# A change to a kernel

A Trainium2 kernel in raw Bass. Each change is traced through the code before it is run; then its result is given, and at the end why.

## The inputs

From the reference program:

~~~python
D_MODEL = 1024
BATCH = 1
SEQ = 256
DEPTH = 1
N_MEM = 256
N_HEADS_A = 8
HEAD_DIM_A = 64
WIDTH_A = N_HEADS_A * HEAD_DIM_A
DILATED_PATTERNS = ((128, 1), (512, 4), (2048, 16))
N_HEADS_B = 8
QK_NOPE_DIM = 64
QK_ROPE_DIM = 32
V_DIM_B = 64
WIDTH_B = N_HEADS_B * V_DIM_B
Q_LORA_RANK = 256
KV_LORA_RANK = 128
ROPE_THETA = 10000.0
MIX_WIDTH = WIDTH_A + WIDTH_B
IN_PROJ_WIDTH = 3 * WIDTH_A + Q_LORA_RANK + KV_LORA_RANK + QK_ROPE_DIM
NUM_BUCKETS = 32
MAX_DISTANCE = 1024
N_HEADS_MEM = 4
HEAD_DIM_MEM = D_MODEL // N_HEADS_MEM
N_EXPERTS = 32
TOP_K = 4
D_EXPERT = D_MODEL
SWIGLU_LIMIT = 7.0
SWIGLU_ALPHA = 1.702
EXPERT_BLOCK = 256
Q_BLOCK = 128
EPS = 1e-6
NEG_INF = -1e30
kernel_name = "hybrid_dilated_mla_moe_encoder"
_drawn_inputs = setup_inputs
def setup_inputs(seed: int = 0) -> dict:
    key = jax.random.key(seed)
    ks = jax.random.split(key, 32)
    f32 = jnp.float32
    L = DEPTH
    def nrm(k, shape, scale):
        return jax.random.normal(k, shape, f32) * scale
    def gain(k, shape):
        return 1.0 + 0.05 * jax.random.normal(k, shape, f32)
    x = nrm(ks[0], (BATCH, SEQ, D_MODEL), 1.0)
    mem = nrm(ks[1], (BATCH, N_MEM, D_MODEL), 1.0)
    positions = (jnp.arange(SEQ, dtype=jnp.int32)[None, :]
                 + jax.random.randint(ks[2], (BATCH, 1), 0, 1024, dtype=jnp.int32))
    return {
        "x": x,
        "mem": mem,
        "positions": positions,
        "g_mix": gain(ks[3], (L, D_MODEL)),
        "w_in": nrm(ks[4], (L, D_MODEL, IN_PROJ_WIDTH), D_MODEL ** -0.5),
        "g_q_a": gain(ks[5], (L, Q_LORA_RANK)),
        "w_q_b": nrm(ks[6], (L, Q_LORA_RANK, N_HEADS_B * (QK_NOPE_DIM + QK_ROPE_DIM)), Q_LORA_RANK ** -0.5),
        "g_kv_a": gain(ks[7], (L, KV_LORA_RANK)),
        "w_kv_b": nrm(ks[8], (L, KV_LORA_RANK, N_HEADS_B * (QK_NOPE_DIM + V_DIM_B)), KV_LORA_RANK ** -0.5),
        "rel_bias": nrm(ks[9], (NUM_BUCKETS, N_HEADS_A), 0.5),
        "g_out_a": gain(ks[10], (L, WIDTH_A)),
        "g_out_b": gain(ks[11], (L, WIDTH_B)),
        "w_o": nrm(ks[12], (L, MIX_WIDTH, D_MODEL), MIX_WIDTH ** -0.5),
        "g_xattn": gain(ks[13], (L, D_MODEL)),
        "g_mem": gain(ks[14], (L, D_MODEL)),
        "w_mq": nrm(ks[15], (L, D_MODEL, D_MODEL), D_MODEL ** -0.5),
        "w_mkv": nrm(ks[16], (L, D_MODEL, 2 * D_MODEL), D_MODEL ** -0.5),
        "w_mo": nrm(ks[17], (L, D_MODEL, D_MODEL), D_MODEL ** -0.5),
        "g_moe": gain(ks[18], (L, D_MODEL)),
        "w_router": nrm(ks[19], (L, D_MODEL, N_EXPERTS), D_MODEL ** -0.5),
        "b_router": nrm(ks[20], (L, N_EXPERTS), 0.01),
        "w_gate_up": nrm(ks[21], (L, N_EXPERTS, D_MODEL, 2 * D_EXPERT), D_MODEL ** -0.5),
        "b_gate_up": nrm(ks[22], (L, N_EXPERTS, 2 * D_EXPERT), 0.02),
        "w_down": nrm(ks[23], (L, N_EXPERTS, D_EXPERT, D_MODEL), D_EXPERT ** -0.5),
        "b_down": nrm(ks[24], (L, N_EXPERTS, D_MODEL), 0.02),
        "g_final": gain(ks[25], (D_MODEL,)),
    }
def setup_inputs(seed=0):
    import zlib
    import numpy as np
    out = dict(_drawn_inputs(seed))
    spreads = {}
    factors = {'g_xattn': 3.959, 'g_mem': 2.746, 'b_gate_up': 6.829, 'b_down': 7.861, 'b_router': 3.597}
    for name, (base, spread) in spreads.items():
        noise = np.random.default_rng([zlib.crc32(name.encode()), seed]).standard_normal(out[name].shape)
        drawn = base * np.exp(spread * noise) if base else spread * noise
        out[name] = __import__('jax').numpy.asarray(drawn.astype(out[name].dtype))
    for name, factor in factors.items():
        out[name] = (out[name] * factor).astype(out[name].dtype)
    return out
~~~

## The kernel

This version passes the check below. Parts that the changes do not touch are left out, as marked.

~~~python
import concourse.bass as bass
from concourse import mybir
from contextlib import ExitStack
import numpy as np
P = 128
D = 1024
SEQ = 256
TT = SEQ // P
KC = D // P
HEADS, DH = 8, 64
WA = HEADS * DH
QL, KVL = 256, 128
ROPE, NOPE = 32, 64
DQB = NOPE + ROPE
ZW = 3 * WA + QL + KVL + ROPE
ZN = ZW // 4
MH, MDH = 4, 256
NB = 32
NE, TOPK = 32, 4
BLK = 64
NOVF = SEQ * TOPK // BLK
NARROW, SMALL = NE - 1, 32
# ... lines 23 to 38 left out
LIMIT, ALPHA = 7.0, 1.702
# ... lines 40 to 44 left out
C_ID = 0
# ... lines 46 to 53 left out
G_MIX, G_X, G_MEM, G_MOE, G_OUT, G_QA, G_KVA = 0, 8, 16, 24, 32, 40, 42
# ... lines 55 to 73 left out
def encoder_kernel(nc, x, xT, mem, memT, pos, pos_col, posk, consts, log_counts, w_in, w_q_b, w_kv_b, rel_cur, rel_prev, w_o,
# ... lines 75 to 82 left out
    with ctx:
        def sb(name, cols, dt=f32):
            return ctx.enter_context(nc.sbuf_tensor(name, [P, cols], dt))
# ... lines 86 to 127 left out
        ident = cst[:, C_ID:C_ID + P]
        def win(k, lo=0, n=ZW):
# ... lines 130 to 157 left out
        xgT = gate_s = col_area(0, 512)
        hT = sig_s = col_area(512, 512)
# ... lines 160 to 166 left out
        up_s = h_s = extra_area(0, 512)
# ... lines 168 to 176 left out
        pick = spl(turn_area(1323, TT * BLK), TT)
        bsel = turn_area(1451, BLK // 2).bitcast(bf16)
# ... lines 179 to 192 left out
        quad = ctx.enter_context(nc.psum_tensor("quad", [P, 2048], f32))
        bank = [quad[:, 512 * i:512 * (i + 1)] for i in range(4)]
# ... lines 195 to 197 left out
        names = """
# ... lines 199 to 208 left out
            xg_copied xgT_mm mask_ready rank_mm gate_in gate_e gates_ready gtT_mm gtT_ready counts_ready
            chunks_used parts_used gathered xg_ready scattered hid_mm hid_ready out_copied gsel_mm gsel_ready
            pick_ready bsel_ready gtok_ready gate_ready sig_ready up_ready gu_ready hmid_ready bgu_ready
            y_done f_sq f_scaled fin_pool fin_act fin_ready
        """.split()
        S = {n: ctx.enter_context(nc.semaphore(n)) for n in names}
# ... lines 215 to 269 left out
        block = ctx.enter_context(nc.Block())
        @block.sync
# ... lines 272 to 393 left out
        @block.scalar
        def _(act):
# ... lines 396 to 421 left out
            def mem_columns(k):
# ... lines 423 to 426 left out
                act.activation(nT[:, k, :], memT_flat[:, k * SEQ:(k + 1) * SEQ], ACT.Copy,
                               scale=gain[:, G_MEM + k:G_MEM + k + 1]).then_inc(S["mT_ready"], 1)
# ... lines 429 to 432 left out
            for i in range(0, 8, 2):
                act.wait_ge(S["z_mm"], i + 1)
                act.activation(z[:, i // 4, (i % 4) * ZN:(i % 4 + 1) * ZN], bank[i][:, 0:ZN], ACT.Copy,
                               scale=stats_of["x"][3][:, i // 4:i // 4 + 1]).then_inc(S["z_act"], 1)
# ... lines 437 to 450 left out
            def mem_values_out(j, b):
                act.wait_ge(S["v_mm"], j + 1)
                t, n = divmod(j, 2)
                act.activation(v_mem[:, t, n * 512:(n + 1) * 512], bank[b][:, :], ACT.Copy,
                               scale=stats_of["mem"][3][:, t:t + 1]).then_inc(S["v_ready"], 1)
# ... lines 456 to 458 left out
            for j in range(4):
                act.wait_ge(S["qb_mm"], j + 1)
                t, n = divmod(j, 2)
                act.activation(qb[:, t, n * 384:(n + 1) * 384], bank[j][:, 0:384], ACT.Copy,
                               scale=stats_of["z"][3][:, t:t + 1]).then_inc(S["qb_ready"], 1)
            for j in range(2):
                act.wait_ge(S["aT_mm"], j + 1)
                act.activation(qT_a[:, 2 * j:2 * j + 2, :], spl(bank[j][:, :], 2), ACT.Copy,
                               scale=-DH ** -0.5).then_inc(S["qTa_ready"], 1)
# ... lines 468 to 472 left out
            for j in range(4):
                act.wait_ge(S["q96_mm"], j + 1)
                act.activation(qT96[0:DQB, 2 * j:2 * j + 2, :], spl(bank[j][0:DQB, :], 2), ACT.Copy,
                               scale=DQB ** -0.5).then_inc(S["q96_ready"], 1)
# ... lines 477 to 479 left out
            def exponentials(c):
# ... lines 481 to 483 left out
                for g in range(2):
                    for t in range(TT):
                        u = 4 * c + 2 * g + t
                        src = score[c % NSET][:, g, t, :] if c < 4 else score_banks[:, c % 2, g, t, :]
                        ins = act.activation(score[c % NSET][:, g, t, :], src, ACT.Exp, bias=nmax[:, u:u + 1],
                                             scale=-1.0 if c < 4 else 1.0, accum_out=den[:, u:u + 1])
# ... lines 490 to 495 left out
            def pair_out(c):
                act.wait_ge(S["pv_mm"], c + 1)
                o = bank[PV_BANKS[c]][:, 0:SEQ]
                act.activation(oT[:, c, :], o, ACT.Copy, scale=gain[:, G_OUT + c:G_OUT + c + 1]).then_inc(S["oT_ready"], 1)
# ... lines 500 to 520 left out
            for j in range(4):
                act.wait_ge(S["qm_mm"], j + 1)
                act.activation(qT_m[:, 2 * j:2 * j + 2, :], spl(bank[4 + j][:, :], 2), ACT.Copy,
                               scale=MDH ** -0.5).then_inc(S["qm_ready"], 1)
            def mem_transposed(v):
                act.wait_ge(S["pmT_mm"], v + 1)
                if v >= 2:
                    act.wait_ge(S["om_mm"], v - 1)
                act.activation(probT_m[:, v % 2, :, :], spl(bank[2 + v % 2][:, :], 2), ACT.Copy).then_inc(S["pmT_ready"], 1)
            def mem_out(v):
                act.wait_ge(S["om_mm"], v + 1)
                act.activation(oT_m[:, 2 * v:2 * v + 2, :], spl(bank[4 + v % 2][:, :], 2), ACT.Copy).then_inc(S["om_ready"], 1)
            act.wait_ge(S["rs_ready"], SCALES["h"])
            for u in range(MH * TT):
                act.wait_ge(S["mmax_ready"], u + 1)
                if u >= NL:
                    act.wait_ge(S["pmT_mm"], (u - NL) // TT + 1)
                act.activation(prob_m[:, u % NL, :], bank[(0, 1, 6, 7)[u % 4]][:, 0:SEQ], ACT.Exp, bias=nm8[:, u:u + 1],
                               scale=stats_of["h"][3][:, u % TT:u % TT + 1],
                               accum_out=dn8[:, u:u + 1]).then_inc(S["em_ready"], 1)
                if u % TT == 1 and u >= 3:
                    mem_transposed(u // TT - 1)
                if u == 7:
                    mem_out(0)
            mem_transposed(MH - 1)
            for v in range(1, MH):
                mem_out(v)
            fetch_table(2, ACT.Sqrt)
            def piece_squared(j):
                t, lo, n = PIECES[j]
                act.wait_ge(S["h2_ready"], j + 1)
                act.activation(bank[PIECE_BANKS[j]][:, 0:n], h[:, t, lo:lo + n], ACT.Square, scale=D ** -0.5,
                               accum_out=piece_sum[j]).then_inc(S["h2_sq"], 1)
            def token_root(t):
                act.wait_ge(S["ms_ready"], MEANS["h2"] + t)
                act.activation(stats_of["h2"][2][:, t:t + 1], stats_of["h2"][1][:, t:t + 1], ACT.Sqrt).then_inc(S["root_ready"], 1)
            for j in range(3):
                piece_squared(j)
            token_root(0)
            for j in range(3, 5):
                piece_squared(j)
            token_root(1)
            def gathered_copy(w):
                act.wait_ge(S["gathered"], w + 2)
                act.activation(xg_s, bank[2][:, :], ACT.Copy).then_inc(S["xg_copied"], 1)
            for t in range(TT):
                act.wait_ge(S["gate_in"], t + 1)
                act.activation(eg[:, t, :], top[:, t, 0:TOPK], ACT.Exp, bias=nmax0[:, t:t + 1],
                               accum_out=esum[:, t:t + 1])
                act.activation(ex[:, t, :], lg[:, t, :], ACT.Exp, bias=nmax0[:, t:t + 1]).then_inc(S["gate_e"], 1)
            for i in range(2):
                act.wait_ge(S["gathered"], i + 1)
                act.activation(xg_s[:, 256 * i:256 * (i + 1)], bank[2 + i][:, 0:256], ACT.Copy).then_inc(S["xg_copied"], 1)
            act.wait_ge(S["gtT_mm"], 1)
            act.activation(gT, bank[4][0:NE, 0:SEQ], ACT.Copy).then_inc(S["gtT_ready"], 1)
            act.wait_ge(S["gtT_ready"], 1)
            act.wait_ge(S["xg_ready"], 2)
            act.wait_ge(S["gsel_ready"], 1)
            for t in range(TT):
                for n in range(2):
                    ins = act.activation(bank[4 + 2 * t + n][:, :], h[:, t, n * 512:(n + 1) * 512], ACT.Copy)
            ins.then_inc(S["out_copied"], 1)
            act.wait_ge(S["counts_ready"], 2)
            items = act.value_load(items_i[0:1, :], min_val=NE, max_val=NITEM - 1)
# ... lines 585 to 595 stand in the diff
                act.activation(gsel, bank[2][:, 0:TT * P], ACT.Copy).then_inc(S["gsel_ready"], 1)
                act.wait_ge(S["chunks_used"], w * NCH + NCH)
                for i in range(2):
                    act.activation(o_s[:, 256 * i:256 * (i + 1)], bank[3][:, 256 * i:256 * (i + 1)],
                                   ACT.Copy).then_inc(S["out_copied"], 1)
# ... lines 601 to 611 stand in the diff
            act.activation(spare[:, 0:512], bank[4][:, :], ACT.Square, scale=D ** -0.5,
                           accum_out=ss[:, 0:1]).then_inc(S["f_sq"], 1)
            act.wait_ge(S["y_done"], 2)
            act.activation(col_area(0, D), y_banks[:, D:2 * D], ACT.Square, scale=D ** -0.5,
                           accum_out=ss[:, 2:3]).then_inc(S["f_sq"], 1)
            root("f", 2)
            for n, gained in ((0, "f_scaled"), (1, "fin_pool")):
                act.wait_ge(S[gained], 2 - n)
                if n == 0:
                    act.wait_ge(S["rs_ready"], SCALES["f"])
                act.activation(h[:, 0, n * 512:(n + 1) * 512], h[:, 0, n * 512:(n + 1) * 512], ACT.Copy,
                               scale=rs[:, 0:1]).then_inc(S["fin_act"], 1)
        @block.gpsimd
        def _(pool):
            pool.wait_ge(S["mem_row_out"], 1)
            for j in range(4):
                pool.wait_ge(S["kT_ready"], j + 1)
                pool.tensor_tensor(kT_mem[:, 2 * j:2 * j + 2, :], kT_mem[:, 2 * j:2 * j + 2, :],
                                   over(mem_row.unsqueeze(1), [P, 2, SEQ]), ALU.mult).then_inc(S["kT_scaled"], 1)
                if j == 2:
                    pool.wait_ge(S["bias_ev"], 8)
                    add_counts(pool, 0, 0)
            pool.wait_ge(S["bias_ev"], 16)
            add_counts(pool, 0, 1)
            pool.wait_ge(S["bias_ev"], 24)
            add_counts(pool, 1, 0)
            for c in range(NPAIR):
                if c % 4:
                    pool.wait_ge(S["osq_ready"], c + 1)
                    if c % 4 > 1:
                        pool.wait_ge(S["oss_pool"], sums_through(c - 1))
                    pool.tensor_tensor(square_sum[:, c // 4, :], square_sum[:, c // 4, :], square_s[:, c % 2, :],
                                       ALU.add).then_inc(S["oss_pool"], 1)
            pool.wait_ge(S["wm_mm"], 5)
            pool.memset(o_s, 0.0)
            pool.memset(gsel, 0.0).then_inc(S["gsel_ready"], 1)
            pool.wait_ge(S["ld_wr"], 32)
            pool.wait_ge(S["f_scaled"], 1)
            pool.tensor_tensor(h[:, 0, 512:D], h[:, 0, 512:D], g_row[:, 512:D], ALU.mult).then_inc(S["fin_pool"], 1)
        @block.vector
        def _(dve):
            links = [0]
            def link(ins):
                links[0] += 1
                ins.then_inc(S["vec_chain"], 1)
                dve.wait_ge(S["vec_chain"], links[0])
            def mean_square(of, n, width):
                ss, ms = stats_of[of][0][:, 0:n], stats_of[of][1][:, 0:n]
                dve.tensor_scalar(ms, ss, 1.0 / width, EPS, ALU.mult, ALU.add).then_inc(S["ms_ready"], 1)
            def refine(of, n):
                ms, y0, rs = (a[:, 0:n] for a in stats_of[of][1:4])
                nw = nwt[:, 0:n]
                dve.wait_ge(S["root_ready"], MEANS[of])
                link(dve.reciprocal(y0, y0))
                link(dve.tensor_tensor(nw, ms, y0, ALU.mult))
                link(dve.scalar_tensor_tensor(nw, nw, -0.5, y0, ALU.mult, ALU.mult))
                if of in SCALES:
                    dve.scalar_tensor_tensor(rs, nw, 1.5, y0, ALU.add, ALU.mult).then_inc(S["rs_ready"], 1)
                    dve.wait_ge(S["rs_ready"], SCALES[of])
                else:
                    link(dve.scalar_tensor_tensor(rs, nw, 1.5, y0, ALU.add, ALU.mult))
                return rs
# ... lines 674 to 703 left out
            link(dve.tensor_scalar(cnt_t, ang, float(1 / (2 * np.pi)), magic, ALU.mult, ALU.add))
            link(dve.tensor_scalar(cnt_t, cnt_t, -magic, None, ALU.add))
# ... lines 706 to 708 left out
            for c in (c1, c2, c3):
                link(dve.scalar_tensor_tensor(ang, cnt_t, -c, ang, ALU.mult, ALU.add))
# ... lines 711 to 713 left out
            dve.tensor_scalar(red, red, -1.0, float(np.pi / 2), ALU.mult, ALU.add).then_inc(S["trig_in"], 1)
# ... lines 715 to 742 left out
            dve.tensor_scalar(ms[:, 0:2], ss[:, 0:2], 1.0 / QL, EPS, ALU.mult, ALU.add)
            dve.tensor_scalar(ms[:, 2:4], ss[:, 2:4], 1.0 / KVL, EPS, ALU.mult, ALU.add).then_inc(S["ms_ready"], 1)
# ... lines 745 to 757 left out
            def rotary_key(t):
# ... lines 759 to 762 left out
                link(dve.tensor_tensor(kd[:, :, NOPE + half:DQB], over(tm[2], full), over(tm[3], full), ALU.add))
            def rotary_query(t):
# ... lines 765 to 767 left out
                dve.tensor_tensor(b, tm[2], tm[3], ALU.add).then_inc(S["rope_ready"], 1)
# ... lines 769 to 785 left out
            def bias_out(f):
# ... lines 787 to 789 left out
                dve.tensor_reduce(bias[:, t, :, k0:k0 + 16].rearrange("p h k -> p k h"),
                                  bank[f % 4][:, 0:384].rearrange("p (k h s) -> p k h s", k=16, s=3), X,
                                  ALU.add).then_inc(S["bias_ev"], 1)
# ... lines 793 to 798 left out
            def score_minima(c):
# ... lines 800 to 804 left out
                for g in range(2):
                    for t in range(TT):
                        u = 4 * c + 2 * g + t
                        ins = dve.tensor_tensor_reduce(score[c % NSET][:, g, t, :], score_banks[:, c % 2, g, t, :],
                                                       bias[:, t, 2 * c + g, :], 1.0, 3.0e38, ALU.add, ALU.min,
# ... lines 810 to 836 left out
            dve.tensor_scalar(stats_of["o"][1], bank[7][:, 0:4], 1.0 / WA, EPS, ALU.mult, ALU.add).then_inc(S["ms_ready"], 1)
# ... lines 838 to 844 left out
            for i, j in enumerate(WO_ORDER):
# ... lines 846 to 855 left out
                dve.scalar_tensor_tensor(hs, bank[WO_BANKS[j]][:, :], rs[:, 2 * t + g:2 * t + g + 1], hs,
                                         ALU.mult, ALU.add).then_inc(S["h_ready"], 1)
# ... lines 858 to 881 left out
            def residual(j):
# ... lines 883 to 885 left out
                dve.tensor_tensor(hs, bank[PIECE_BANKS[j]][:, 0:n], hs, ALU.add).then_inc(S["h2_ready"], 1)
# ... lines 887 to 892 left out
            def partial_mean(j, i):
                ss = piece_sum
                dve.wait_ge(S["h2_sq"], 4)
                link(dve.scalar_tensor_tensor(ss[i], ss[j], EPS, ss[i], ALU.add, ALU.add))
            def token_rs(t):
# ... lines 898 to 900 left out
                if t == 0:
                    dve.scalar_tensor_tensor(ms[:, 0:1], piece_sum[0], EPS, piece_sum[2], ALU.add,
                                             ALU.add).then_inc(S["ms_ready"], 1)
                else:
                    dve.tensor_tensor(ms[:, 1:2], piece_sum[3], piece_sum[4], ALU.add).then_inc(S["ms_ready"], 1)
# ... lines 906 to 908 left out
                link(dve.tensor_scalar(nw, nw, -0.5, 1.5, ALU.mult, ALU.add))
                dve.tensor_tensor(rs[:, t:t + 1], nw, y0[:, t:t + 1], ALU.mult).then_inc(S["rs_ready"], 1)
                dve.wait_ge(S["rs_ready"], SCALES["h2"] + t)
            def top_experts(t):
                dve.wait_ge(S["rt_mm"], t + 1)
                link(dve.scalar_tensor_tensor(lg[:, t, :], bank[t][:, 0:NE], stats_of["h2"][3][:, t:t + 1], brow, ALU.mult,
                                              ALU.add))
# ... lines 916 to 921 left out
                dve.tensor_scalar(nmax0[:, t:t + 1], top[:, t, 0:1], -1.0, None, ALU.mult).then_inc(S["gate_in"], 1)
                link(dve.tensor_scalar(unset[:, t, :], mask_bf[:, t, :], BIG, -BIG, ALU.mult, ALU.add))
            def places(t):
                dve.wait_ge(S["rank_mm"], t + 1)
                link(dve.tensor_tensor(place_e[:, t, :], bank[(7, 4)[t]][:, 0:NE], unset[:, t, :], ALU.add))
            def choose(e, off, tiles=range(TT)):
                for t in tiles:
                    dve.tensor_scalar(pick[:, t, :], cst[:, bass.ds(off + C_IOTA, BLK)], place_e[:, t, bass.ds(e, 1)],
                                      stats_of["h2"][3][:, t:t + 1], ALU.is_equal, ALU.mult).then_inc(S["pick_ready"], 1)
            def choose_bias(e):
                dve.tensor_copy(bsel[0:96, :], over(cst[0:96, bass.ds(e + C_MOD, 1)], [96, BLK])).then_inc(S["bsel_ready"], 1)
            def columns_out(src, c, n):
                halves = gain[:, G_MOE:G_MOE + KC].rearrange("p (n c) -> p c n", n=2)[:, c:c + n, :]
                cols = [a[:, c * P:(c + n) * P].rearrange("p (c n s) -> p c n s", c=n, n=2) for a in (xgT, src)]
                dve.tensor_tensor(cols[0], cols[1], over(halves.unsqueeze(3), [P, n, 2, BLK]), ALU.mult).then_inc(S["xg_ready"], 1)
# ... lines 937 to 959 left out
            cnt = bank[4][:, NE:2 * NE]
            link(dve.tensor_scalar(extra, cnt, float(BLK), None, ALU.is_gt))
            for m in range(2, SEQ // BLK):
                link(dve.scalar_tensor_tensor(extra, cnt, float(m * BLK), extra, ALU.is_gt, ALU.add))
            dve.tensor_copy(last_cnt, cnt[:, NARROW:NE])
            dve.tensor_copy(last0_i, extra[:, 0:1])
            dve.tensor_scalar(first_i, extra[:, 0:1], 1.0, None, ALU.add).then_inc(S["counts_ready"], 1)
            dve.wait_ge(S["gate_e"], 2)
            link(dve.reciprocal(ersum, esum))
            for t in range(TT):
                dve.scalar_tensor_tensor(gates_e[:, t, :], ex[:, t, :], ersum[:, t:t + 1], mask_bf[:, t, :], ALU.mult,
                                         ALU.mult).then_inc(S["gates_ready"], 1)
            dve.wait_ge(S["xgT_mm"], 1)
            columns_out(bank[2][:, 256:512], 0, 2)
            dve.wait_ge(S["xgT_mm"], 2)
            columns_out(bank[3], 2, 2)
            own = extra[:, NARROW:NE]
            link(dve.tensor_scalar(own, last_cnt, 1.0 / SMALL, -0.5 - 0.5 / SMALL, ALU.mult, ALU.add))
            link(dve.tensor_scalar(own, own, magic, None, ALU.add))
            link(dve.tensor_scalar(own, own, -magic, 0.0, ALU.add, ALU.max))
            link(dve.tensor_reduce(total_f, extra, X, ALU.add))
            dve.tensor_scalar(items_i, total_f, float(NE), None, ALU.add).then_inc(S["counts_ready"], 1)
            link(dve.tensor_scalar(cum, extra, 1.0, None, ALU.add))
            a, b = cum, cum2
            for s in (1, 2, 4, 8, 16):
                dve.tensor_copy(b[:, 0:s], a[:, 0:s])
                link(dve.tensor_tensor(b[:, s:NE], a[:, s:NE], a[:, 0:NE - s], ALU.add))
                a, b = b, a
            ends = a
            dve.tensor_copy(end_i, ends)
            dve.tensor_scalar(last_i, ends, -1.0, None, ALU.add).then_inc(S["ends_ready"], 1)
            item = cst[:, C_ITEM:C_ITEM + NITEM]
            def item_table(lo, n):
                full, it, part = [P, n, NE], item[:, lo:lo + n], ge_ends[:, 0:n, :]
                eid, beg = eid_f[:, lo:lo + n], beg_f[:, lo:lo + n]
                link(dve.tensor_tensor(part, over(it.unsqueeze(2), full), over(ends.unsqueeze(1), full), ALU.is_ge))
                link(dve.tensor_reduce(eid, part, X, ALU.add))
                link(dve.tensor_tensor(part, part, over(ends.unsqueeze(1), full), ALU.mult))
                link(dve.tensor_reduce(beg, part, X, ALU.max))
                dve.tensor_scalar(eid_i[:, lo:lo + n], eid, float(NE - 1), None, ALU.min)
                link(dve.tensor_tensor(beg, it, beg, ALU.subtract))
                rows = rows_f[:, 0:n]
                link(dve.tensor_scalar(rows, eid, float(NARROW), 1.0, ALU.is_lt, ALU.add))
                link(dve.scalar_tensor_tensor(off_i[:, lo:lo + n], beg, float(SMALL), rows, ALU.mult, ALU.mult))
            def place_gates(w, block):
                copies = P // block
                e_now = dve.value_load(eid_i[0:1, bass.ds(w, 1)], min_val=0, max_val=NE - 1)
                off_now = dve.value_load(off_i[0:1, bass.ds(w, 1)], min_val=0, max_val=SEQ - block)
                for t in range(TT):
                    ins = dve.tensor_scalar(gtok[:, t, :].rearrange("p (n s) -> p n s", n=copies),
                                            over(cst[:, bass.ds(off_now + C_IOTA, block)].unsqueeze(1), [P, copies, block]),
                                            place_e[:, t, bass.ds(e_now, 1)], gates_e[:, t, bass.ds(e_now, 1)], ALU.is_equal,
                                            ALU.mult)
                ins.then_inc(S["gtok_ready"], 1)
            def choose_next(w):
                nxt = w + 1
                e_nxt = dve.value_load(eid_i[0:1, bass.ds(nxt, 1)], min_val=0, max_val=NE - 1)
                off_nxt = dve.value_load(off_i[0:1, bass.ds(nxt, 1)], min_val=0, max_val=SEQ - SMALL)
                dve.wait_ge(S["gathered"], w + 2)
                choose(e_nxt, off_nxt)
                dve.wait_ge(S["chunks_used"], w * NCH + 1)
                choose_bias(e_nxt)
# ... lines 1022 to 1037 stand in the diff
                gathered_out(w + 1)
                place_gates(w, block)
            item_table(0, 4)
            dve.wait_ge(S["counts_ready"], 2)
            items = dve.value_load(items_i[0:1, :], min_val=NE, max_val=NITEM - 1)
            whole_item(0)
            dve.wait_ge(S["gsel_mm"], 1)
            for lo, n in ((4, 12), (16, 16), (32, 16), (48, 4)):
                item_table(lo, n)
            wide = dve.value_load(end_i[0:1, NARROW - 1:NARROW], min_val=NARROW, max_val=NITEM - 1)
            with dve.Fori(1, wide) as w:
                whole_item(w)
            with dve.Fori(wide, items) as w:
                whole_item(w, SMALL)
            ss, ms, y0, rs = stats_of["f"]
            def out_scaled(t, n):
                dve.scalar_tensor_tensor(h[:, t, n * 512:(n + 1) * 512], bank[4 + 2 * t + n][:, :], rs[:, t:t + 1],
                                         g_row[:, n * 512:(n + 1) * 512], ALU.mult, ALU.mult).then_inc(S["fin_ready"], 1)
            ss4 = ss[:, 0:4].rearrange("p (t n) -> p t n", n=2)
            dve.memset(ss[:, 3:4], 0.0)
            dve.wait_ge(S["ld_wr"], 32)
            dve.wait_ge(S["y_done"], 1)
            link(dve.tensor_copy(h[:, 0, 512:D], bank[5][:, :]))
            dve.tensor_tensor_reduce(spare[:, 512:D], h[:, 0, 512:D], bank[5][:, :], 1.0 / D, 0.0, ALU.mult, ALU.add,
                                     ss[:, 1:2]).then_inc(S["f_scaled"], 1)
            dve.wait_ge(S["f_sq"], 1)
            dve.tensor_tensor(h[:, 0, 0:512], bank[4][:, :], g_row[:, 0:512], ALU.mult).then_inc(S["f_scaled"], 1)
            dve.wait_ge(S["f_scaled"], 2)
            dve.wait_ge(S["f_sq"], 2)
            dve.scalar_tensor_tensor(ms[:, 0:2], ss4[:, :, 0], EPS, ss4[:, :, 1], ALU.add, ALU.add).then_inc(S["ms_ready"], 1)
            rs = refine("f", 2)
            out_scaled(1, 0)
            out_scaled(1, 1)
        @block.tensor
        def _(pe):
            mm = pe.matmul
            pe.wait_ge(S["warm_ready"], 1)
            for i in range(9):
                mm(bank[7][:, :], warm[:, 0:P], warm[:, :], start=True, stop=True)
            for k in range(KC):
                pe.wait_ge(S["xT_ready"], k + 1)
                pe.wait_ge(ld_eighth[k], 16)
                for t, n in ([(t, n) for n in range(4) for t in range(TT)] if k == 0 else
                             [(t, n) for t in range(TT) for n in range(4)]):
                    if k == 0 and (t, n) == (0, 2):
                        pe.wait_ge(S["ld_half"], 16)
                    ins = mm(bank[4 * t + n][:, 0:ZN], nT[:, k, t * P:(t + 1) * P], win(k, n * ZN, ZN),
                             start=(k == 0), stop=(k == KC - 1))
                    if k == KC - 1:
                        ins.then_inc(S["z_mm"], 1)
                    elif (t, n) == (TT - 1, 3):
                        ins.then_inc(S["xT_used"], 1)
            pe.wait_ge(S["ld_cst"], 32)
            def latent_columns():
                pe.wait_ge(S["z_act"], 4)
                pe.wait_ge(S["z_vec"], 4)
                for c in range(3):
                    for t in range(TT):
                        ins = pe.transpose(bank[6 + c // 2][:, c % 2 * SEQ + t * P:c % 2 * SEQ + (t + 1) * P],
                                           z[:, t, 3 * WA + c * P:3 * WA + (c + 1) * P], ident)
                ins.then_inc(S["zT_mm"], 1)
            def memory_row():
                pe.wait_ge(S["mem_rs"], 1)
                for t in range(TT):
                    ins = mm(bank[0][:, t * P:(t + 1) * P], over(stats_of["mem"][3][:, t:t + 1], [P, P]), ident,
# ... lines 1103 to 1140 left out
            for c in range(8):
                if c % 2 == 0:
                    pe.wait_ge(S["qb_ready"], c // 2 + 1)
                for t in range(TT):
                    ins = pe.transpose(bank[c // 2][:, c % 2 * SEQ + t * P:c % 2 * SEQ + (t + 1) * P],
                                       z[:, t, c * P:(c + 1) * P], ident)
# ... lines 1147 to 1184 left out
            for src, first, done in ((qb, 0, S["q96_mm"]), (k96, 4, S["k96_mm"])):
# ... lines 1186 to 1188 left out
                for j in range(4):
                    if not first:
                        pe.wait_ge(S["bias_ev"], 29 + j)
                    for hd in (2 * j, 2 * j + 1):
                        for t in range(TT):
                            ins = pe.transpose(bank[first + j][0:DQB, hd % 2 * SEQ + t * P:hd % 2 * SEQ + (t + 1) * P],
                                               src[:, t, hd * DQB:(hd + 1) * DQB], ident)
# ... lines 1196 to 1211 left out
            def probs_transposed(c):
# ... lines 1213 to 1216 left out
                for g in range(2):
                    for t in range(TT):
                        for m in range(TT):
                            ins = pe.transpose(bank[4 + g][:, m * SEQ + t * P:m * SEQ + (t + 1) * P],
                                               score[c % NSET][:, g, t, m * P:(m + 1) * P], ident)
# ... lines 1222 to 1250 left out
            def mixed_columns(t, b):
                pe.wait_ge(S["h_ready"], 3 * t + 4 + b)
                for j in range(4):
                    c = 4 * b + j
                    ins = pe.transpose(bank[2 * t + b][:, j * P:(j + 1) * P], h[:, t, c * P:(c + 1) * P], ident)
# ... lines 1256 to 1331 left out
            def mem_probs(hd):
# ... lines 1333 to 1335 left out
                for t in range(TT):
                    for m in range(TT):
                        ins = pe.transpose(bank[2 + hd % 2][:, m * SEQ + t * P:m * SEQ + (t + 1) * P],
                                           prob_m[:, (2 * hd + t) % NL, m * P:(m + 1) * P], ident)
# ... lines 1340 to 1376 left out
            def columns(i):
                t, lo, n = PIECES[i]
                pe.wait_ge(S["h2_ready"], i + 1)
                for c in range(n // P):
                    ins = pe.transpose(bank[COLUMN_BANKS[i]][:, c * P:(c + 1) * P], h[:, t, lo + c * P:lo + (c + 1) * P], ident)
# ... lines 1382 to 1409 left out
            def first_gather(t, i):
                for n in range(2):
                    lo = n * 512 + i * 256
                    ins = mm(bank[2 + i][n * BLK:(n + 1) * BLK, 0:256], pick[:, t, :], h[:, t, lo:lo + 256],
# ... lines 1414 to 1426 left out
            mm(bank[4][:, 0:NE], ones_bf[:, :], mask_bf[:, 0, :], start=True, stop=False)
            mm(bank[4][:, 0:NE], up_bf[:, :], mask_bf[:, 1, :], start=False, stop=True)
            mm(bank[4][:, NE:2 * NE], ones_bf[:, :], mask_bf[:, 0, :], start=True, stop=False)
            mm(bank[4][:, NE:2 * NE], ones_bf[:, :], mask_bf[:, 1, :], start=False, stop=True).then_inc(S["rank_mm"], 1)
            def gather():
                for t in range(TT):
                    for n in range(2):
                        ins = mm(bank[2][n * BLK:(n + 1) * BLK, :], pick[:, t, :], h[:, t, n * 512:(n + 1) * 512],
                                 start=(t == 0), stop=(t == TT - 1))
                ins.then_inc(S["gathered"], 1)
            def gathered_columns(w):
                pe.wait_ge(S["xg_copied"], w + 2)
                for c in range(4):
                    ins = pe.transpose(bank[3][:, c * P:(c + 1) * P], xg_s[:, c * P:(c + 1) * P], ident)
                ins.then_inc(S["xgT_mm"], 1)
            def scatter():
                for t in range(TT):
                    for n in range(2):
                        lo = n * BLK
                        ins = mm(bank[4 + 2 * t + n][:, :], gsel[lo:lo + BLK, t * P:(t + 1) * P], o_s[lo:lo + BLK, :],
                                 start=False, stop=False, skip_group_check=True)
                return ins
            def last_scatter(t, i):
                a, b = 256 * i, 256 * (i + 1)
                for n in range(2):
                    lo = n * BLK
                    ins = mm(bank[4 + 2 * t + n][:, a:b], gsel[lo:lo + BLK, t * P:(t + 1) * P], o_s[lo:lo + BLK, a:b],
                             start=False, stop=True, skip_group_check=True)
                return ins
            def hidden_rows(n, block):
                b, lo = divmod(n * block, P)
                return bank[b][lo:lo + block, :]
            def biases(w, block=BLK):
                pe.wait_ge(S["bsel_ready"], w + 1)
                for n in range(4):
                    mm(hidden_rows(n, block), bsel[0:96, 0:block], bgu[0:96, n * 512:(n + 1) * 512], start=True, stop=False)
            def chunk_in(j):
                if pair_second(j):
                    j -= 1
                if j not in ld_tail:
                    pe.wait_ge(ld_slot[j % NSLOT], 16 * (loads_before(j) + pieces(j)))
            def quarter_in(j, q):
                if j in ld_tail:
                    pe.wait_ge(ld_tail[j][q], 32)
            def item(w, j, block=BLK):
                pe.wait_ge(S["xg_ready"], w + 1)
                for k in range(KC):
                    if k == 2:
                        pe.wait_ge(S["xg_ready"], w + 2)
                    if k % ROWS == 0:
                        chunk_in(j + k // ROWS)
                    for n in range(4):
                        if n % 2 == 0:
                            quarter_in(j + k // ROWS, k % ROWS * 2 + n // 2)
                        lo = k % 4 * P + k // 4 * BLK
                        ins = mm(hidden_rows(n, block), xgT[:, lo:lo + block],
                                 up_rows(j, k)[:, n * 512:(n + 1) * 512], start=False, stop=(k == KC - 1))
                        if j < LEAD * NCH and n % 2 and 2 * (k % ROWS) + n // 2 < 3:
                            ins.then_inc(S["parts_used"], 1)
                    if k % ROWS == ROWS - 1:
                        ins.then_inc(S["chunks_used"], 1)
                    if block == SMALL:
# ... lines 1489 to 1501 stand in the diff
                pe.wait_ge(S["out_copied"], w * 2 + 1)
                gather()
                scatter().then_inc(S["scattered"], 1)
                gathered_columns(w + 1)
            def between(w, k):
                if k == 1:
                    pe.wait_ge(S["gsel_ready"], w + 1)
                    pe.wait_ge(S["pick_ready"], w * TT + 2 * TT)
                    gather()
                if k == 3:
                    pe.wait_ge(S["out_copied"], w * 2 + 1)
                    scatter().then_inc(S["scattered"], 1)
                if k == 5:
# ... lines 1515 to 1520 stand in the diff
                        pe.wait_ge(S["gtok_ready"], w + 1)
                        for t in range(TT):
                            ins = pe.transpose(bank[2][:, t * P:(t + 1) * P],
                                               gtok[:, t, :], ident)
                        ins.then_inc(S["gsel_mm"], 1)
                    if f % (2 * ROWS) == 0:
                        chunk_in(j + NGU + f // (2 * ROWS))
                    quarter_in(j + NGU + f // (2 * ROWS), f % (2 * ROWS))
                    lo, sums = f % 4 * P + f // 4 * block, BLK // block
                    lhs = hT[:, lo:lo + block]
                    for n in range(2):
                        row = n * BLK + f % sums * block
                        ins = mm(bank[3][row:row + block, :], lhs,
                                 down_rows(j, f)[:, n * 512:(n + 1) * 512], start=(f < sums), stop=(f >= KC - sums))
                    if j < LEAD * NCH and f % (2 * ROWS) < 2 * ROWS - 1:
                        ins.then_inc(S["parts_used"], 1)
                    if f % (2 * ROWS) == 2 * ROWS - 1:
                        ins.then_inc(S["chunks_used"], 1)
            def end_of(e):
                return pe.value_load(end_i[0:1, e:e + 1], min_val=1, max_val=NITEM - 1)
            biases(0)
            pe.wait_ge(S["pick_ready"], 2)
            first_gather(1, 0).then_inc(S["gathered"], 1)
            first_gather(1, 1).then_inc(S["gathered"], 1)
            pe.wait_ge(S["counts_ready"], 1)
            zeros_in(4)
            for i in range(2):
                pe.wait_ge(S["xg_copied"], i + 1)
                for c in range(2 * i, 2 * i + 2):
                    lo = 256 + c % 2 * P
                    ins = pe.transpose(bank[2 + i][:, lo:lo + P], xg_s[:, c * P:(c + 1) * P], ident)
                ins.then_inc(S["xgT_mm"], 1)
            pe.wait_ge(S["gates_ready"], 2)
            for t in range(TT):
                ins = mm(bank[4][0:NE, t * P:(t + 1) * P], gates_e[:, t, :], ident, start=False, stop=False,
                         skip_group_check=True)
            ins.then_inc(S["gtT_mm"], 1)
            pe.wait_ge(S["counts_ready"], 1)
            first = pe.value_load(first_i[0:1, :], min_val=1, max_val=NITEM - 1)
            with pe.Fori(0, first) as w:
                item(w, 0)
            def down_biases():
                pe.wait_ge(S["gtT_ready"], 1)
                pe.wait_ge(S["ld_late"], 64)
                for t in range(TT):
                    for n in range(2):
                        ins = mm(bank[4 + 2 * t + n][:, :], gT[:, t * P:(t + 1) * P], bdn[:, n * 512:(n + 1) * 512],
                                 start=False, stop=False, skip_group_check=True)
            pe.wait_ge(S["ends_ready"], 1)
            for e in range(1, NE):
                if e == NE // 2:
                    down_biases()
                if e == NARROW:
                    for n in range(4):
                        mm(hidden_rows(n, BLK), up_bf[0:96, 0:BLK], bgu[0:96, n * 512:(n + 1) * 512], start=False, stop=True)
                    biases(end_of(e - 1), SMALL)
                with pe.Fori(end_of(e - 1), end_of(e)) as w:
                    item(w, e * NCH, BLK if e < NARROW else SMALL)
            items = end_of(NE - 1)
            pe.wait_ge(S["gsel_ready"], items + 1)
            pe.wait_ge(S["out_copied"], items * 2)
            for t in range(TT):
# ... lines 1583 to 1586 left out
def kernel(x, mem, positions, g_mix, w_in, g_q_a, w_q_b, g_kv_a, w_kv_b, rel_bias, g_out_a, g_out_b, w_o,
# ... lines 1588 to 1598 left out
    def by_group(w):
        w = np.asarray(w).reshape(KC, P, D).transpose(1, 0, 2)
        groups = [w[:, :, lo:hi].reshape(P, -1) for lo, hi in ((0, 512), (512, 768), (768, 1024))]
# ... lines 1602 to 1609 left out
    ins = {
        "x": np.asarray(x)[0], "xT": np.concatenate([gains, by_column(np.asarray(x)[0])], axis=1), "mem": np.asarray(mem)[0], "memT": by_column(np.asarray(mem)[0]), "pos": pos, "pos_col": pos.reshape(TT, P).T,
        "posk": np.repeat(pos.reshape(SEQ // 4, 4).T, NB, axis=0),
        "consts": consts, "log_counts": log_counts,
        "w_in": w_in[0], "w_q_b": w_q_b[0], "w_kv_b": w_kv_b[0],
        "rel_cur": np.tile(rel_cur, (P // NB, 1)), "rel_prev": np.tile(rel_prev, (P // NB, 1)),
# ... lines 1616 to 1629 left out
~~~

## The check

Each version is built for the chip and then run in the instruction-level simulator with its race detector on. The run must end, and the outputs must be finite and agree with the reference within bounds. A version can fail by a data race, a semaphore race, a deadlock, NaN or inf, wrong values, a read of memory that it has not written, or a refusal by the build. The simulator fills memory that was never written with NaN and refuses most reads of bytes that still belong to an earlier tile.

## Change 1, to the kernel above

~~~diff
--- before.py
+++ after.py
@@ -585,11 +585,13 @@
             act.wait_ge(S["ends_ready"], 1)
             wide = act.value_load(end_i[0:1, NARROW - 1:NARROW], min_val=NARROW, max_val=NITEM - 1)
             def sigmoids(w):
-                act.wait_ge(S["gate_ready"], w + 1)
-                act.activation(sig_s, gate_s, ACT.Sigmoid, scale=ALPHA).then_inc(S["sig_ready"], 1)
-            def rest_of_item(w):
-                act.wait_ge(S["hid_mm"], w + 1)
                 for i in range(2):
+                    lo, hi = 256 * i, 256 * (i + 1)
+                    act.wait_ge(S["gate_ready"], w * 2 + (i + 1))
+                    act.activation(sig_s[:, lo:hi], gate_s[:, lo:hi], ACT.Sigmoid, scale=ALPHA).then_inc(S["sig_ready"], 1)
+            def rest_of_item(w, block):
+                for i in range(2):
+                    act.wait_ge(S["hid_mm"], w * 2 + (2 if block == BLK else i + 1))
                     act.activation(hT[:, 256 * i:256 * (i + 1)], bank[2][:, 256 * i:256 * (i + 1)], ACT.Copy).then_inc(S["hid_ready"], 1)
                 act.wait_ge(S["gsel_mm"], w + 1)
                 act.wait_ge(S["scattered"], w + 1)
@@ -601,11 +603,11 @@
             with act.Fori(0, wide) as w:
                 sigmoids(w)
                 gathered_copy(w + 1)
-                rest_of_item(w)
+                rest_of_item(w, BLK)
             with act.Fori(wide, items) as w:
                 gathered_copy(w + 1)
                 sigmoids(w)
-                rest_of_item(w)
+                rest_of_item(w, SMALL)
             fetch_table(4, ACT.Sqrt)
             ss, ms, y0, rs = stats_of["f"]
             act.wait_ge(S["y_done"], 1)
@@ -1022,16 +1024,18 @@
             def activated(w, block):
                 n = 2 * block
                 gate_in, up_in = bank[0][0:n, :], bank[1][:, :] if block == BLK else bank[0][n:2 * n, :]
-                gate, up, sig, hid = gate_s[0:n, :], up_s[0:n, :], sig_s[0:n, :], h_s[0:n, :]
                 dve.wait_ge(S["chunks_used"], w * NCH + NGU)
-                dve.tensor_scalar(gate, gate_in, LIMIT, None, ALU.min).then_inc(S["gate_ready"], 1)
-                dve.tensor_scalar(up, up_in, LIMIT, -LIMIT, ALU.min, ALU.max).then_inc(S["up_ready"], 1)
-                dve.wait_ge(S["gate_ready"], w + 1)
-                dve.wait_ge(S["up_ready"], w + 1)
-                dve.scalar_tensor_tensor(up, up, 1.0, gate, ALU.add, ALU.mult).then_inc(S["gu_ready"], 1)
-                dve.wait_ge(S["sig_ready"], w + 1)
-                dve.wait_ge(S["gu_ready"], w + 1)
-                dve.tensor_tensor(hid, up, sig, ALU.mult).then_inc(S["hmid_ready"], 1)
+                for i in range(2):
+                    lo, hi = 256 * i, 256 * (i + 1)
+                    gate, up, sig, hid = gate_s[0:n, lo:hi], up_s[0:n, lo:hi], sig_s[0:n, lo:hi], h_s[0:n, lo:hi]
+                    dve.tensor_scalar(gate, gate_in[:, lo:hi], LIMIT, None, ALU.min).then_inc(S["gate_ready"], 1)
+                    dve.tensor_scalar(up, up_in[:, lo:hi], LIMIT, -LIMIT, ALU.min, ALU.max).then_inc(S["up_ready"], 1)
+                    dve.wait_ge(S["gate_ready"], w * 2 + (i + 1))
+                    dve.wait_ge(S["up_ready"], w * 2 + (i + 1))
+                    dve.scalar_tensor_tensor(up, up, 1.0, gate, ALU.add, ALU.mult).then_inc(S["gu_ready"], 1)
+                    dve.wait_ge(S["sig_ready"], w * 2 + (i + 1))
+                    dve.wait_ge(S["gu_ready"], w * 2 + (i + 1))
+                    dve.tensor_tensor(hid, up, sig, ALU.mult).then_inc(S["hmid_ready"], 1)
             def whole_item(w, block=BLK):
                 choose_next(w)
                 activated(w, block)
@@ -1489,13 +1493,17 @@
                         between(w, k)
                 if block == BLK:
                     ahead_of_activations(w)
-                pe.wait_ge(S["hmid_ready"], w + 1)
-                for c in range(4):
-                    ins = pe.transpose(bank[2][:, c * P:(c + 1) * P], h_s[:, c * P:(c + 1) * P], ident)
-                ins.then_inc(S["hid_mm"], 1)
+                hidden_columns(w, 0)
+                if block == BLK:
+                    hidden_columns(w, 1)
                 biases(w + 1, block)
                 pe.wait_ge(S["xg_ready"], w + 3)
                 down(w, j, block)
+            def hidden_columns(w, i):
+                pe.wait_ge(S["hmid_ready"], w * 2 + (i + 1))
+                for c in (2 * i, 2 * i + 1):
+                    ins = pe.transpose(bank[2][:, c * P:(c + 1) * P], h_s[:, c * P:(c + 1) * P], ident)
+                ins.then_inc(S["hid_mm"], 1)
             def ahead_of_activations(w):
                 pe.wait_ge(S["gsel_ready"], w + 1)
                 pe.wait_ge(S["pick_ready"], w * TT + 2 * TT)
@@ -1515,6 +1523,8 @@
                     gathered_columns(w + 1)
             def down(w, j, block):
                 for f in range(KC):
+                    if f == 1 and block == SMALL:
+                        hidden_columns(w, 1)
                     if f in (0, 2):
                         pe.wait_ge(S["hid_ready"], w * 2 + (f // 2 + 1))
                     if f == KC - 2:
~~~

### Trace

**Step 1. Hunks in order.**
- ACT, `sigmoids`: one 512-column Sigmoid becomes two of 256. The wait on `gate_ready` becomes `w * 2 + (i + 1)`, and `sig_ready` gets two increments an item.
- ACT, `rest_of_item(w, block)`: the `hid_mm` wait moves into the copy loop. It is `w*2+2` for BLK and `w*2+i+1` for SMALL. It reads `bank[2]` and writes `hT`.
- ACT loops: `BLK` or `SMALL` is passed to `rest_of_item`.
- DVE, `activated`: two column halves, with `gate_ready`, `up_ready`, `gu_ready` and `hmid_ready` each incremented twice an item. It reads `bank[0]` and `bank[1]` (BLK) or `bank[0]` only (SMALL).
- PE, `item`: the four transposes become `hidden_columns(w, 0)`, plus `hidden_columns(w, 1)` before `biases` for BLK only.
- PE, `hidden_columns`: waits `hmid_ready` at `w*2+i+1`, makes two transposes into `bank[2]`, and increments `hid_mm` once.
- PE, `down`: for SMALL, `hidden_columns(w, 1)` comes at `f == 1`.

**Step 2. Do the counts agree?** Item 0: DVE raises `gate_ready` to 1, then 2. ACT waits 1 and 2, and raises `sig_ready` to 1 and 2. DVE waits those same values. Item 5: ACT waits 11 and 12, and ten increments precede them. `hmid_ready` reaches 11 and 12, which PE waits for. `hid_mm` gets two increments an item in both block sizes, so the move from wide to small items keeps the formula `w*2+...` valid. `hid_ready` was already two an item. The printed code shows no other waiter on these five semaphores. Each is raised by one engine only, so no different increment can meet a wait.

**Step 3. Aliased buffers.** `xgT = gate_s`, `hT = sig_s` and `up_s = h_s` share bytes. Can the copy into `hT[:, 0:256]` destroy sigmoid values still wanted? For SMALL it follows `hid_mm` at `2w+1`, which follows `hmid_ready` at `2w+1`, the increment of the multiply that reads `sig[:, 0:256]`. The second multiply reads columns 256 to 511, which are disjoint. The second copy follows `hid_mm` at `2w+2`, and so the second multiply.

Can `sigmoids(w+1)` overwrite `hT` under `down(w)`? It needs `gate_ready` of item w+1, which follows `chunks_used` at `(w+1)*NCH+NGU`. PE issues those matmuls after `down(w)`, and the Trainium skill's tensor engine page says that matmuls complete in program order. That holds.

`gathered_out(w + 1)` fills `xgT` after `activated`. By then DVE has waited `sig_ready` and `gu_ready` at `2w+2`, so both readers of `gate_s` are done.

**Step 4. `bank[2]` between PE and ACT in the small items.** Does the second pair of transposes meet ACT's copy of the first half in the same bank? At `f == 0`, PE executes `pe.wait_ge(S["hid_ready"], w * 2 + (f // 2 + 1))`, which is `2w+1`, raised on completion of that copy. The transposes at `f == 1` come later in PE's queue. ACT then waits `hid_mm` at `2w+2` before its second copy. PE and ACT take turns. For BLK, ACT waits `2w+2` before either copy, so PE has finished its writes.

`hT` columns: f = 0, 1, 4 and 5 use `lo` below 256. f = 2, 3, 6 and 7 use the second half, after the wait at `f == 2` for `2w+2`. That closes too.

**Step 5. No cyclic wait?** PE's wait on `xg_ready` at `w+3` stands before `down`, and for SMALL before the second `hidden_columns`. DVE reaches `gathered_out(w+1)` after `activated(w)`, whose second half needs only ACT's second Sigmoid. ACT issues that before any wait on `hid_mm`. So DVE advances without PE's second transposes, and no cycle appears.

**Step 6. What did the old `hmid_ready` wait also protect?** Formerly `pe.wait_ge(S["hmid_ready"], w + 1)` preceded `biases(w + 1, block)`. That single increment came after every DVE read of the hidden sums. `biases` issues `mm(hidden_rows(n, block), bsel..., start=True, stop=False)` for n = 0..3, all 512 columns.

For BLK, both `hidden_columns` calls precede it, so `hmid_ready` has reached `2w+2`. By then the second half's gate and up reads of `bank[0]` and `bank[1]` are finished, since DVE waited `gate_ready` and `up_ready` at `2w+2`. The wide items are ordered.

**Step 7. The same place for SMALL (32 rows).** `hidden_rows(n, 32)` gives `divmod(32n, 128)`: bank 0, rows 0, 32, 64 and 96. DVE's operands are `gate_in = bank[0][0:64, :]` and `up_in = bank[0][64:128, :]`. PE runs `hidden_columns(w, 0)`, waiting only `hmid_ready >= 2w+1`, makes two transposes, and enters `biases(w + 1, SMALL)`.

With w = 31 as a sample, PE needs 63. DVE reaches 63 at the last instruction of i = 0. It then issues `dve.tensor_scalar(gate, gate_in[:, 256:512], ...)` and `dve.tensor_scalar(up, up_in[:, 256:512], ...)`, both reading `bank[0]`.

Does a wait inside `biases` order PE behind these? It has `pe.wait_ge(S["bsel_ready"], w + 1)` called with w+1, so 33. The first expert's selection is evidently count 1, although its call is in left-out lines. `choose_next(w)` raises the count to w+2 through `choose_bias(e_nxt)`. `whole_item` calls `choose_next(w)` before `activated(w, block)`, so 33 is met before the halves begin. The wait orders nothing after it.

Other candidates: `between` waits `gsel_ready`, `pick_ready` and `out_copied`, and `gathered_columns` waits `xg_copied`. All of these are earlier stages. `xg_ready` at `w+3` would cover the reads, but it is placed after `biases`. `hmid_ready` at `2w+2` is awaited only at `f == 1`, later still.

So PE writes `bank[0]` with `start=True` over columns 256 to 511 while DVE reads the same columns. Nothing orders them. The Trainium skill's PSUM page adds that a TensorE write and a VectorE read on one bank and quadrant at once is a collision.

**Step 8. Is that path run?** `with pe.Fori(end_of(e - 1), end_of(e))` at e = 31 passes `SMALL`. `ends` accumulates `extra + 1`, so each expert, the last included, has at least one item. `biases(w + 1, block)` is unconditional inside it. The timing is also close: PE has two transposes to do while DVE has two PSUM reads of 256 columns to do.

**Step 9. Operands.** The slices are of tensors already in use, fp32 and partition-aligned as before, with 256 columns. No new name lacks a writer: `h_s` rows 64 to 127 in small items hold values from item 0, which is always wide.

**Step 10. Weighing.** The counts, aliases, `bank[2]` and progress hold. The first fault to be met is the unordered pair in step 7: the small items' bias matmuls into `bank[0]` against DVE's second-half reads. It would also give wrong hidden values, but the race detector should report the conflict first. The forecast is a data race in the first small item.

Verdict before the run: it fails with a data race (chance of passing: 4 in 100).

### Result

The version failed with a data race.

~~~text
PsumBankConflict: PSUM bank conflict (core 0): PE WRITE(quad) and the earlier DVE READ(quad) both use PSUM bank 0, partitions 0-31, and nothing orders them: the earlier instruction is DVE instruction #816 and engine PE is only synchronized with DVE instructions through #815.
Prior Instruction I-2457 : DVE TensorScalarPtr out=[dt.float32@work_set+320:[[4672, 64], [1, 256]]] in=[dt.float32@quad_set+256:[[2048, 64], [1, 256]], 7] op0=AluOpType.min reverse0=False op1=AluOpType.bypass reverse1=False apply_transpose=False is_tensor_scalar_addr=False is_scalar_tensor_tensor=False is_tensor_tensor_scan=False negate_second_output=False  update:S[gate_ready]++1
Current Instruction I-7606 :  PE Matmult wait:S[bsel_ready]>=R[PE_tmp_7558] out=[dt.float32@quad_set:[[2048, 32], [1, 512]]] in=[dt.bfloat16@work_set+4224:[[9344, 96], [1, 512]], dt.bfloat16@work_set+7126:[[9344, 96], [1, 32]]] start_tensor_calc=True stop_tensor_calc=False tile_size=(128, 32) tile_position=(0, 0) 
~~~

## Trying a fix

Step 7 found this fault. DVE #816 is the second-half `gate_in` read of `bank[0]` (start 256). PE has synchronized only through #815, and I-7606 is the bias matmul. PE needs a wait that DVE raises after both halves; `xg_ready` at `w + 3` already supplies it before `down`.

~~~diff
--- before.py
+++ after.py
@@ -1497,6 +1497,6 @@
                 if block == BLK:
                     hidden_columns(w, 1)
+                pe.wait_ge(S["xg_ready"], w + 3)
                 biases(w + 1, block)
-                pe.wait_ge(S["xg_ready"], w + 3)
                 down(w, j, block)
             def hidden_columns(w, i):
~~~

`columns_out` gives two increments before the loop, so `w + 3` is the one from `gathered_out(w + 1)`, which DVE issues after both halves of `activated(w)`. The bias matmuls then follow every read of `bank[0]`. They raise no semaphore, so no wait should depend on their old place. Wide items get the same later order, and the column halves stay. The remaining risk is an interaction in left-out lines, likely small, or a second fault hidden so far. Chance of passing: 90 in 100.

The patched version passed the check.

The run confirms that `biases` behind the `xg_ready` wait is ordered; the patched version was not run on a chip. The patch cures the fault and keeps the halves, with more order than needed: wide items were already ordered, and their bias matmuls now also wait for `gathered_out(w + 1)`. By step 6, moving the call for `SMALL` alone should suffice. That `w + 3` comes from `gathered_out(w + 1)` rests on left-out lines, which the try does not say.

## Why change 1 failed

A PE write and a DVE read of one PSUM bank and the same partitions must be ordered, whichever columns they touch; and a `start=True` matmul may replace sums only after every read of them. Formerly the single `hmid_ready` increment of an item followed every such read, so the wait ahead of `biases` protected them. The message reports the missing order on the bank, and the Trainium skill's PSUM page agrees: colliding readers mostly get wrong data. Even without overlap in time, an early matmul would replace the sums. On the chip the second half could come out wrong (not run).

The trace in hindsight. The forecast was right, and step 7 decided it.

Step 9 is wrong in one detail that changes nothing: in small items, `h_s` rows 64 to 127 hold the last wide item's values, not those of item 0, since every wide item rewrites them.

Step 7 assumed the first selection's count from left-out lines; the message confirms only that the matmul waits on `bsel_ready`. Steps 3 and 5 rest partly on the unseen body of `gathered_out`. So does step 7's remark that `xg_ready` at `w+3` would cover the reads, which the pass of the patched version bears out. The closeness in time in step 8 is not shown by any run and is not needed. The wrong values that step 10 mentions are not shown by any run either. The failing run shows that no other wait joins PE to the second-half gate read, the one read that its message names.

To carry over. When a stage guarded by one increment is split into halves with two, check each later access that relied on the old increment, and see which half's count it now follows. Here it was a full-width `start=True` matmul into a bank that another engine still had to read.
